# A change to a kernel

A Trainium2 kernel in raw Bass. Each change is traced through the code before it is run; then its result is given, and at the end why.

## The inputs

From the reference program:

~~~python
D_MODEL = 1024
BATCH = 1
SEQ = 256
DEPTH = 2
GRID_W = 64
CTX_LEN = 256
N_HEADS = 16
N_KV_HEADS = 4
HEAD_DIM = 64
GROUP = N_HEADS // N_KV_HEADS
ROPE_THETA = 10000.0
Q_BLOCK = 128
CONV_WIDTH = 3
SC_WIDTH = D_MODEL
DN_HEADS = 8
DN_DIM = 128
DN_CHUNK = 64
D_FF = 2816
N_BRANCH = 3
N_SUB = 3
EPS = 1e-6
ATT_Q = N_HEADS * HEAD_DIM
ATT_KV = N_KV_HEADS * HEAD_DIM
DN_W = DN_HEADS * DN_DIM
BRANCH_W = ATT_Q
SPLIT_SIZES = (ATT_Q, ATT_KV, ATT_KV, SC_WIDTH, SC_WIDTH, SC_WIDTH, 3 * DN_W, DN_W, DN_HEADS, DN_HEADS, DN_HEADS, DN_HEADS, N_BRANCH * D_MODEL)
D_IN_PROJ = ATT_Q + 2 * ATT_KV + 3 * SC_WIDTH + 4 * DN_W + 4 * DN_HEADS + N_BRANCH * D_MODEL
kernel_name = 'hybrid_dit_gqa_shortconv_gdn_macaron'
_drawn_inputs = setup_inputs
def setup_inputs(seed: int = 0) -> dict:
    key = jax.random.key(seed)
    ks = jax.random.split(key, 24)
    f32 = jnp.float32
    D = D_MODEL
    def nrm(k, shape, scale):
        return jax.random.normal(k, shape, f32) * scale
    dt = jnp.exp(jax.random.uniform(ks[17], (DEPTH, 2, DN_HEADS), f32, math.log(1e-3), math.log(1e-1)))
    return {
        'x': nrm(ks[0], (BATCH, SEQ, D), 1.0),
        'c': nrm(ks[1], (BATCH, D), 1.0),
        'ctx': nrm(ks[2], (BATCH, CTX_LEN, D), 1.0),
        'c_ctx': nrm(ks[3], (D,), 1.0),
        'w_ada': nrm(ks[4], (DEPTH, D, 3 * N_SUB * D), 0.5 * D ** -0.5),
        'b_ada': nrm(ks[5], (DEPTH, 3 * N_SUB * D), 0.02),
        'norm_g': 1.0 + nrm(ks[6], (DEPTH, N_SUB, D), 0.05),
        'ffn_w1': nrm(ks[7], (DEPTH, 2, D, D_FF), D ** -0.5),
        'ffn_w3': nrm(ks[8], (DEPTH, 2, D, D_FF), D ** -0.5),
        'ffn_w2': nrm(ks[9], (DEPTH, 2, D_FF, D), D_FF ** -0.5),
        'w_in': nrm(ks[10], (DEPTH, D, D_IN_PROJ), D ** -0.5),
        'b_in': nrm(ks[11], (DEPTH, D_IN_PROJ), 0.02),
        'q_norm_g': 1.0 + nrm(ks[12], (DEPTH, HEAD_DIM), 0.05),
        'k_norm_g': 1.0 + nrm(ks[13], (DEPTH, HEAD_DIM), 0.05),
        'sc_conv': nrm(ks[14], (DEPTH, CONV_WIDTH, SC_WIDTH), CONV_WIDTH ** -0.5),
        'dn_conv': nrm(ks[15], (DEPTH, CONV_WIDTH, 3 * DN_W), CONV_WIDTH ** -0.5),
        'dn_a_log': jnp.log(jax.random.uniform(ks[16], (DEPTH, 2, DN_HEADS), f32, 1.0, 16.0)),
        'dn_dt_bias': dt + jnp.log(-jnp.expm1(-dt)),
        'dn_norm_g': 1.0 + nrm(ks[18], (DEPTH, DN_DIM), 0.05),
        'w_br': nrm(ks[19], (DEPTH, N_BRANCH, BRANCH_W, D), BRANCH_W ** -0.5),
        'w_out': nrm(ks[20], (DEPTH, D, D), D ** -0.5),
        'final_norm_g': 1.0 + nrm(ks[21], (D,), 0.05),
    }
def setup_inputs(seed=0):
    import zlib
    import numpy as np
    out = dict(_drawn_inputs(seed))
    spreads = {}
    factors = {'ctx': 2.742, 'b_in': 4.514, 'q_norm_g': 8.0, 'k_norm_g': 8.0, 'dn_norm_g': 7.252}
    for name, (base, spread) in spreads.items():
        noise = np.random.default_rng([zlib.crc32(name.encode()), seed]).standard_normal(out[name].shape)
        drawn = base * np.exp(spread * noise) if base else spread * noise
        out[name] = __import__('jax').numpy.asarray(drawn.astype(out[name].dtype))
    for name, factor in factors.items():
        out[name] = (out[name] * factor).astype(out[name].dtype)
    return out
~~~

## The kernel

This version passes the check below. Parts that the changes do not touch are left out, as marked.

~~~python
from contextlib import ExitStack, contextmanager
import numpy as np
import concourse.bass as bass
from concourse import mybir
D = 1024
KT = D // 128
SEQ, CTX = 256, 256
T = CTX + SEQ
TC = T // 128
DEPTH = 2
HD = 64
NH, NKV = 16, 4
# ... lines 13 to 98 left out
def build(nc, stream, h_in, vecs_in, rows_in, wab_in, consts_in, cond_in, gcd, out):
# ... lines 100 to 105 left out
    with ctx:
# ... lines 107 to 145 left out
        bank = [ctx.enter_context(nc.psum_tensor(f"bank{i}", [128, 512], f32)) for i in range(8)]
# ... lines 147 to 238 left out
        dve_step, act_step = sem("dve_step"), sem("act_step")
        A = {n: sem(n) for n in (
            "a_x", "a_sq", "a_sum", "a_rstd", "a_norm", "a_swap", "a_done", "a_vx", "a_vturn", "a_vtok",
            "q_high", "q_low", "s_sum", "s_max", "s_exp", "s_scaled", "s_turned", "s_pt", "s_pv", "att_hi", "att_low", "gate_raw")}
# ... lines 243 to 301 left out
        def last_of(pairs, n):
            return 0 <= n < len(pairs) and (n + 1 == len(pairs) or pairs[n + 1][0] != pairs[n][0])
# ... lines 304 to 362 left out
        def _(pool):
# ... lines 364 to 418 left out
            def attention(l):
                c0 = CTX if l == DEPTH - 1 else 0
                for t in range(2):
                    pool.wait_ge(A["q_high"], 10 * l + t + 1)
                    pool.tensor_tensor(kl[:, t, :], kT[:, t, :], kh[:, t, :].bitcast(f32), ALU.subtract).then_inc(A["q_low"], 1)
                for j in range(8):
                    pool.wait_ge(A["q_high"], 10 * l + j + 3)
                    pool.tensor_tensor(bl[:, j, c0:T], q_tile(j)[:, c0:T], bh[:, j, c0:T].bitcast(f32), ALU.subtract).then_inc(A["q_low"], 1)
# ... lines 427 to 435 left out
        def _(act):
# ... lines 437 to 880 left out
            def norm_k(l, k):
                wait(act, A["a_done"], 10 * l + k)
                qk_norm(10 * l + k, kT[:, k, :], 0)
            def qk_norm(na, x, c0):
                act.wait_ge(A["a_x"], na + 1)
                act.activation(asq[:, c0:T], x[:, c0:T], ACT.Square).then_inc(A["a_sq"], 1)
                log_exp()
                act.wait_ge(A["a_sum"], na + 1)
                wait(act, A["a_norm"], na)
                rsqrt(ars[:, c0:T], bank[4][:, c0:T], HD, A["a_rstd"])
            def attention(l):
                c0 = CTX if l == DEPTH - 1 else 0
                L = l * NVL
                na = 10 * l + 2
                def query_high(j):
                    act.wait_ge(A["a_done"], na + j + 1)
                    act.activation(bh[:, j, c0:T], q_tile(j)[:, c0:T], ACT.Copy).then_inc(A["q_high"], 1)
                log_exp()
                for t in range(2):
                    act.wait_ge(A["a_done"], 10 * l + t + 1)
                    act.activation(kh[:, t, :], kT[:, t, :], ACT.Copy).then_inc(A["q_high"], 1)
                for j in range(8):
                    B = P[("q", l)][0] + j // 4
                    act.wait_ge(panel_done, 4 * B + j % 4 + 1)
                    act.wait_ge(A["a_norm"], na + j - 1)
                    bias_in(j % 4, L + V_Q + j, axs[j % 2], c0)
                    act.wait_ge(A["a_x"], na + j + 1)
                    act.wait_ge(A["a_sum"], na + j)
                    act.activation(asq[:, c0:T], axs[j % 2][:, c0:T], ACT.Square).then_inc(A["a_sq"], 1)
                    split(B + 1, j % 4)
                    act.wait_ge(A["a_sum"], na + j + 1)
                    act.wait_ge(A["a_norm"], na + j)
# ... lines 913 to 917 left out
                pairs, n0 = att_pairs(l), att_pairs_before(l)
                N = len(pairs)
# ... lines 920 to 923 left out
                def out_high(n):
                    if last_of(pairs, n):
                        j = pairs[n][0]
# ... lines 927 to 936 left out
                for n, (j, kind) in enumerate(pairs):
# ... lines 938 to 1047 left out
        def _(dve):
# ... lines 1049 to 1562 left out
            def qk_norm(na, gcol, x, dst, c0, panel=None, split_before=0):
                if panel is not None:
                    split(*panel)
                dve.wait_ge(A["a_rstd"], na + 1)
                wait(dve, A["q_low"], split_before)
                stt(out=dst[:, c0:T], in0=x[:, c0:T], scalar=vec[:, gcol:gcol + 1], in1=ars[:, c0:T],
                    op0=ALU.mult, op1=ALU.mult).then_inc(A["a_norm"], 1)
                dve.wait_ge(A["a_swap"], na + 1)
# ... lines 1571 to 1573 left out
                dve.tensor_tensor(dst[:, CTX:T], asw[:, 0:256], asw[:, 256:512], ALU.add).then_inc(A["a_done"], 1)
            def attention(l):
                c0 = CTX if l == DEPTH - 1 else 0
                L = l * NVL
                na = 10 * l + 2
                for j in range(8):
                    qk_norm(na + j, L + V_QG, axs[j % 2], q_tile(j), c0, (P[("q", l)][0] + j // 4 + 1, j % 4),
                            split_before=10 * l + j - 1 if j >= 4 else 0)
                dve.wait_ge(A["a_done"], na + 8)
                pairs, n0 = att_pairs(l), att_pairs_before(l)
                N = len(pairs)
                def out_low(n):
                    if last_of(pairs, n):
                        j = pairs[n][0]
# ... lines 1588 to 1591 left out
                for n, (j, kind) in enumerate(pairs):
# ... lines 1593 to 1734 left out
        def _(pe):
# ... lines 1736 to 2127 left out
                c0 = CTX if l == DEPTH - 1 else 0
                if r == 0:
                    if c0:
                        have(pe, E["head_ready"], DNH * l + DNH - 1)
                        pair_free(G0, 0)
                        for j in range(2):
                            panel(B0, j, bh, bl, c0, hi=21)
                    for s, n in ready:
                        have(pe, s, n)
                if r == 0 and c0:
                    have(pe, E["eo_ready"], DNH * (l + 1))
                    panel(B0, 0, bh, bl, c0, lo=21)
                    v_turn(l)
                    panel(B0, 1, bh, bl, c0, lo=21)
                    pair_free(G0, 2)
                    panel(B0, 2, bh, bl, c0, hi=12)
                    qk_sum(10 * l, 0)
                    panel(B0, 2, bh, bl, c0, lo=12)
                    qk_swap(10 * l, kT[:, 0, :])
                    panel(B0, 3, bh, bl, c0)
                    qk_sum(10 * l + 1, 0)
                    for j in range(4):
                        pair_free(G0 + 1, j)
                        panel(B0 + 1, j, *((uh, ul) if j % 2 == 0 else (bh, bl)), c0)
                        if j == 0:
                            qk_swap(10 * l + 1, kT[:, 1, :])
                elif r == 0:
                    for j in range(4):
                        pair_free(G0, j)
                        panel(B0, j, bh, bl, c0)
                        if j == 0:
                            have(pe, E["eo_ready"], DNH * (l + 1))
                            v_turn(l)
                        if j % 2 == 0:
                            qk_sum(10 * l + j // 2, 0)
                        else:
                            qk_swap(10 * l + j // 2, kT[:, j // 2, :])
                else:
                    for j in range(4):
                        if j == 1:
                            for s, n in ready:
                                have(pe, s, n)
                        if (r, j) != (1, 0):
                            pair_free(G0, j)
                            panel(B0, j, *((uh, ul) if j % 2 == 0 else (bh, bl)), c0)
                with pe.Fori(2 if r == 0 and c0 else 1, 3 if r == 0 else 4) as i:
                    for j in range(4):
                        pair_free(G0 + i, j)
                        panel(B0 + i, j, *((uh, ul) if j % 2 == 0 else (bh, bl)), c0)
            def qk_sum(na, c0):
                pe.wait_ge(A["a_sq"], na + 1)
                mm(bank[4][:, c0:T], cst[:, C_BLK:C_BLK + 128], asq[:, c0:T], start=True, stop=True).then_inc(A["a_sum"], 1)
            def qk_swap(na, dst):
                pe.wait_ge(A["a_norm"], na + 1)
                mm(bank[5][:, 0:256], cst[:, C_PERM:C_PERM + 128], dst[:, CTX:T], start=True, stop=True).then_inc(A["a_swap"], 1)
            def v_turn(l):
                for j in range(2):
                    pe.wait_ge(A["a_vx"], 2 * l + j + 1)
                    for c in range(TC):
                        last = pe.transpose(bank[6 + j][:, 128 * c:128 * c + 128], vraw[:, j, 128 * c:128 * c + 128], ident)
                    last.then_inc(A["a_vturn"], 1)
            def attention(l):
                c0 = CTX if l == DEPTH - 1 else 0
                pe.wait_ge(A["a_vtok"], 2 * l + 2)
                na = 10 * l + 2
                B0, G0 = P[("q", l)]
                pairs, n0 = att_pairs(l), att_pairs_before(l)
                N = len(pairs)
                per, wide = N // 4, 2 if c0 else 1
                B1, _ = P[("br", l, 1)]
                issued = [0]
                def fill(n):
                    while n:
                        t, at = issued[0] // 24, issued[0] % 24
                        k = min(n, 24 - at)
                        if at == 0 and t >= 3:
                            pe.wait_ge(A["gate_raw"], 6 * l + t)
                        panel(B1 + t // 4, t % 4, uh, ul, c0, lo=at, hi=at + k, to=gate_bank(t))
                        issued[0] += k
                        n -= k
# ... lines 2208 to 2219 stand in the diff
                            for a in range(2):
                                r = slice(64 * a, 64 * a + 64)
                                to = bank[2 + 2 * (n % 2) + a]
                                to, keys = (to[:, :], k[r, p, :]) if kind else (to[:, 256 * b:256 * b + 256], k[r, p, 0:CTX])
                                last[a] = mm(to, q[r, j, 128 * b:128 * b + 128], keys, start=i == 0, stop=i == 2)
                    for a in range(2):
                        last[a].then_inc(A["s_sum"], 1)
                def turn(n):
                    if n == 0:
                        if c0:
                            keep_busy(3, 1)
                        pe.wait_ge(A["gate_raw"], 6 * l + 2)
                    for a in range(2):
                        pe.wait_ge(A["s_scaled"], 2 * (n0 + n) + a + 1)
                        for k in range(4):
                            last = pe.transpose(bank[6 + a][:, 128 * k:128 * k + 128], Pb[:, n % 2, a, 128 * k:128 * k + 128], ident)
                        last.then_inc(A["s_turned"], 1)
                def pv(n):
                    j, kind = pairs[n]
                    p = j // 4
                    pe.wait_ge(A["s_pt"], 2 * (n0 + n + 1))
                    if j and pairs[n - 1][0] != j:
                        pe.wait_ge(A["att_low"], 8 * l + j)
                    for b in ((kind,) if kind else (0, 1)):
                        for kt in range(4 if kind else 2):
                            for a in range(2):
                                at = 128 * (kt if kind else 2 * b + kt)
                                last = mm(bank[0][64 * a:64 * a + 64, 128 * b:128 * b + 128], vt[:, p, kt, 64 * a:64 * a + 64],
                                          PT[:, a, at:at + 128], start=kt == 0, stop=kt == (3 if kind else 1))
                    last.then_inc(A["s_pv"], 1)
                for j in range(10):
                    if j == 8:
                        fill(6 * wide)
                    if j == 9:
                        fill(6 * wide)
                    B, at = B0 + j // 4, j % 4
                    if j < 8:
                        if j < 4:
                            pair_free(G0, at)
                        else:
                            pe.wait_ge(A["a_x"], na + j - 3)
                        panel(B, at, uh, ul, c0, hi=6)
                    if j >= 2:
                        qk_swap(na + j - 2, q_tile(j - 2))
                    if j < 8:
                        panel(B, at, uh, ul, c0, lo=6, hi=12)
                    if 1 <= j <= 8:
                        qk_sum(na + j - 1, c0)
                    if j < 8:
                        panel(B, at, uh, ul, c0, lo=12)
                    if j == 8:
                        fill(12 * wide)
                        if c0:
                            keep_busy(2, 1)
                        scores(0)
                    if j == 9:
                        fill(48 - issued[0])
                for n in range(N + 1):
                    r = (n - 1) % per
                    if n + 1 < N:
                        scores(n + 1)
                    if n and r:
                        fill(12 // per)
                    if n:
                        pv(n - 1)
                        fill((12 if r else 24) // per)
                    if n < N:
                        turn(n)
            def gated(l):
                B1, G1 = P[("br", l, 1)]
                c0 = CTX if l == DEPTH - 1 else 0
                pair_free(G1 + 1, 2)
                panel(B1 + 1, 2, uh, ul, c0)
                have(pe, A["att_low"], 8 * l + 7)
                panel(B1 + 1, 3, bh, bl, c0)
                for b in (2, 3):
                    for j in range(4):
                        pair_free(G1 + b, j)
                        panel(B1 + b, j, *((uh, ul) if (b, j) == (3, 2) else (bh, bl)), c0)
            def conv(l):
# ... lines 2300 to 2480 left out
~~~

## The check

Each version is built for the chip and then run in the instruction-level simulator with its race detector on. The run must end, and the outputs must be finite and agree with the reference within bounds. A version can fail by a data race, a semaphore race, a deadlock, NaN or inf, wrong values, a read of memory that it has not written, or a refusal by the build. The simulator fills memory that was never written with NaN and refuses most reads of bytes that still belong to an earlier tile.

## Change 1, to the kernel above

~~~diff
--- before.py
+++ after.py
@@ -2208,12 +2208,10 @@
                 def scores(n):
                     j, kind = pairs[n]
                     p = j // 4
-                    if n == 1:
-                        pe.wait_ge(A["q_low"], 10 * (l + 1))
+                    if n == 0 or pairs[n - 1][0] != j:
+                        pe.wait_ge(A["q_low"], 10 * l + 3 + j)
                     if n >= 2:
                         pe.wait_ge(A["s_exp"], 2 * (n0 + n - 1))
-                    if n == 0:
-                        pe.wait_ge(A["q_low"], 10 * l + 3)
                     last = [None, None]
                     for b in ((kind,) if kind else (0, 1)):
                         for i, (q, k) in enumerate(((bh, kh), (bl, kh), (bh, kl))):
~~~

### Trace

1. The diff has one hunk, in the tensor queue's `scores(n)`. Removed: `if n == 1: pe.wait_ge(A["q_low"], 10 * (l + 1))` and `if n == 0: pe.wait_ge(A["q_low"], 10 * l + 3)`. Added: at n == 0, or where the pair's head tile j changes, `pe.wait_ge(A["q_low"], 10 * l + 3 + j)`. Operands touched by the matmuls below it: `bh`, `bl`, `kh`, `kl`, and banks `2 + 2 * (n % 2) + a`, so banks 2 and 3 for even n, 4 and 5 for odd n.

2. Does the new threshold cover the operands? Pool increments `q_low` once per key tile (2) and once per query tile (8), in order, so 10 per layer. Query j's low part brings it to 10l + 2 + j + 1 = 10l + 3 + j. For l=0: j=0 needs 3, j=4 needs 7, j=7 needs 10. For l=1, j=7 needs 20. These match. The subtract for tile j follows `pool.wait_ge(A["q_high"], 10 * l + j + 3)`, so `bh[:, j]` and both `kh` tiles are also written by then. Operand reads of `scores` are ordered at each first pair of j, and later pairs of the same j follow on the same queue.

3. Can the wait hang or be met by another increment? Every printed `q_low` increment comes from Pool in program order. The largest value asked in layer l is 10l + 10, which Pool reaches by itself once the queries are normalised. PE issues all eight `qk_sum` and `qk_swap` calls before `scores(1)`, and `scores(0)` asks only 10l + 3, as before. No hang or semaphore race shows here.

4. What else did the removed `n == 1` wait hold back? Value 10(l+1) means query 7's low part is done. Backward: Pool waited for `q_high`, ScalarE's `query_high(7)` waited for `a_done` at na + 8, and VectorE gives that `a_done` after its whole `qk_norm` for query 7. So the old wait also placed `scores(1)` after query 7's normalisation. `scores(1)` writes banks 4 and 5, which that normalisation uses: `qk_sum` writes `bank[4]` and `qk_swap` writes `bank[5][:, 0:256]`.

5. Bank 4: is ScalarE's `rsqrt(ars..., bank[4]...)` for query 7 finished before `scores(1)`? The last `qk_swap(na + 7, q_tile(7))` at j = 9 begins with `pe.wait_ge(A["a_norm"], na + 8)`. VectorE's increment follows `dve.wait_ge(A["a_rstd"], na + 8)`, and `A["a_rstd"]` is passed to that `rsqrt` call as its signal. Bank 4 is closed by the `a_norm` wait.

6. Bank 5: the same `qk_swap(na + 7)` writes bank 5 and increments `a_swap` to na + 8. VectorE then passes `dve.wait_ge(A["a_swap"], na + 8)` and consumes the swapped product to form `asw`. The exact instruction stands in omitted lines 1571 to 1573, but `bank[5]` is the only output of the swap, and the printed `a_done` add uses `asw` after it. Which PE instruction waits for that consumption before `scores(1)`?

7. Last layer, l=1, c0=256, wide=2: the fills are 12 and 24 at j = 8 and 12 at j = 9, total 48. At j = 9, after `qk_swap`, `fill(48 - issued[0])` is `fill(0)` and issues nothing. The loop then starts with n = 0 and calls `scores(1)` at once. There n >= 2 is false, so no `s_exp` wait. The new condition holds only if `pairs[0][0]` differs from `pairs[1][0]`. The grouping that `last_of` relies on makes both j = 0, and even j = 1 would ask only 10l + 4, which says nothing of query 7. So the matmul with a = 1, `to = bank[5]`, `start=True`, follows the swap with no wait on VectorE.

8. Layer 0: wide=1 gives 24 issued, then `fill(24)` for t = 1, which skips the `gate_raw` wait (t >= 3 only). Waits inside `panel` are omitted. Layer 1 does not depend on them.

9. Does the time cost of the swap order anything? No: matmuls keep order among themselves, but VectorE reads on its own queue. The Trainium skill's PSUM page says a TensorE write and a VectorE read of one bank and quadrant at once is an unarbitrated collision, and that the guard must be a semaphore. Odd n from 3 on waits for `s_exp`, and even n uses banks 2 and 3, so the hole is at n = 1 alone.

10. Weighing: operand ordering is right and no hang appears. The bank 5 overwrite by `scores(1)` against VectorE's read of query 7's swap is unordered on every schedule in layer 1. Wrong values could follow, but the race detector should report the unordered accesses first. Forecast: a data race on bank 5.

Verdict before the run: it fails with a data race (chance of passing: 4 in 100).

### Result

The version failed with a data race.

~~~text
PsumBankConflict: PSUM bank conflict (core 0): PE WRITE(bank5) and the earlier DVE READ(bank5) both use PSUM bank 5, partitions 0-31, and nothing orders them: the earlier instruction is DVE instruction #1052 and engine PE is only synchronized with DVE instructions through #1051.
Prior Instruction I-8170 : DVE TensorTensor wait:S[a_swap]>=10 out=[dt.float32@scr_set+5120:[[6160, 128], [1, 256]]] in=[dt.float32@bank5_set:[[512, 128], [1, 256]], dt.float32@cst_set+2308:[[2596, 128], [1, 256]]] op=AluOpType.mult  update:S[dve_step]++1
Current Instruction I-16717 :  PE Matmult out=[dt.float32@bank5_set:[[512, 128], [1, 512]]] in=[dt.float32r@scr_r_set+196608:[[3072, 64], [1, 512]], dt.float32r@bh_set+262400:[[4096, 64], [1, 128]]] start_tensor_calc=True stop_tensor_calc=False tile_size=(64, 128) tile_position=(64, 0) 
~~~

## Trying a fix

Steps 6 and 7 find the missing VectorE wait. The message shows it in layer 0: `a_swap` at 10 is na + 8, query 7's bank 5 read, #1052, beyond PE's #1051. `scores(1)` needs `a_done` at na + 8 before writing bank 5.

~~~diff
--- before.py
+++ after.py
@@ -2211,4 +2211,6 @@
                     if n == 0 or pairs[n - 1][0] != j:
                         pe.wait_ge(A["q_low"], 10 * l + 3 + j)
+                    if n == 1:
+                        pe.wait_ge(A["a_done"], na + 8)
                     if n >= 2:
                         pe.wait_ge(A["s_exp"], 2 * (n0 + n - 1))
~~~

VectorE's `a_done` add consumes both halves of `asw`, so its eighth query increment follows the bank 5 read, in both layers. The old wait already implied this count, so no new cycle should arise. The remaining risk is a buffer in left-out lines that reuses query tiles: the old wait also put Pool's later subtractions before `scores(1)`, and the patch does not. A pass is likelier than not. Chance of passing: 77 in 100.

The patched version passed the check.

The run confirms the cure under the check; the patched version was not run on a chip. The new wait ends at the `a_done` add, slightly later than the bank 5 read itself needs, so `scores(1)` is also held behind that add. The looser `q_low` waits stay. The forecast's order of that read before the add rests on left-out lines 1571 to 1573. Its worry about reused query tiles drew no report.

## Why change 1 failed

The deciding rule comes from the Trainium skill's PSUM page: a TensorE write and a VectorE read of one bank and quadrant need a semaphore between them. In the passing kernel, `if n == 1: pe.wait_ge(A["q_low"], 10 * (l + 1))` protected bank 5 through Pool's `q_low`, ScalarE's `q_high` and VectorE's `a_done`. A chip does not arbitrate the two accesses: an overlap raises an error and can spoil VectorE's read, and a matmul that lands before the read replaces the swapped product with scores.

The trace in hindsight. Steps 4 to 7 decided it, and they hold: the removed wait also held `scores(1)` behind query 7's rotation. The emphasis on layer 1 in steps 7, 8 and 10 missed where the message fires: `a_swap>=10` is 2 + 7 + 1, layer 0. The fill counts recount correctly: 6 + 12 + 6 = 24, then 24 more, for layer 0; 12 + 24 + 12 = 48 for layer 1.

Step 6's open consumer, in left-out lines, is settled as the multiply reading 256 columns of bank 5. Step 7's pair order rests on the unprinted `att_pairs`. Step 8's doubt about `panel` is settled for layer 0, since nothing there orders the read. The failing run stopped in layer 0, so layer 1's own race was not shown; the patched version puts the wait in both layers.

To carry over. When a wait is loosened or removed to match one operand, follow the old wait backward through every engine, and check which PSUM banks and other buffers the later instructions use that it alone protected.
